# A change to a kernel

A Trainium2 kernel in Tile. Each change is traced through the code before it is run; then its result is given, and at the end why.

## The inputs

From the reference program:

~~~python
D_MODEL = 1024
BATCH = 1
SEQ = 512
DEPTH = 2
GRID_W = 64
CTX_LEN = 256
EPS = 1e-6
NA_HEAD_DIM = 64
NA_HEADS = D_MODEL // (2 * NA_HEAD_DIM)
NA_WIN_ROWS = 8
NA_WIN_COLS = 16
NA_W = NA_HEADS * NA_HEAD_DIM
GDN_HEAD_DIM = 128
GDN_HEADS = D_MODEL // (2 * GDN_HEAD_DIM)
GDN_W = GDN_HEADS * GDN_HEAD_DIM
GDN_CONV = 5
GDN_CHUNK = 64
EVEN_IN = 3 * NA_W + 4 * GDN_W + 4 * GDN_HEADS
EVEN_MIX = NA_W + GDN_W
MLA_V = 128
MLA_HEADS = D_MODEL // MLA_V
MLA_NOPE = 128
MLA_ROPE = 64
MLA_Q_RANK = 384
MLA_KV_RANK = 256
MLA_IN = MLA_Q_RANK + MLA_KV_RANK + MLA_ROPE
MLA_QBLOCK = 128
ROPE_THETA = 10000.0
PEER_KEYS = 128
PEER_EXPERTS = PEER_KEYS * PEER_KEYS
PEER_HEADS = 8
PEER_TOPK = 16
PEER_DKEY = 256
PEER_BLOCK = 128
N_EVEN = (DEPTH + 1) // 2
N_ODD = DEPTH // 2
kernel_name = 'hybrid_na_gdn_mla_peer_diffusion_trunk'
~~~

The reference program's inputs, by name, type and shape:

~~~text
x: float32 [1, 512, 1024]
c: float32 [1, 1024]
ctx: float32 [1, 256, 1024]
c_ctx: float32 [1024]
ada_w: float32 [2, 1024, 6144]
ada_b: float32 [2, 6144]
norm1_g: float32 [2, 1024]
norm2_g: float32 [2, 1024]
final_g: float32 [1024]
even_w_in: float32 [1, 1024, 3600]
even_conv_w: float32 [1, 5, 1536]
gdn_a_log: float32 [1, 2, 4]
gdn_dt_bias: float32 [1, 2, 4]
gdn_norm_g: float32 [1, 128]
na_rpb: float32 [1, 8, 15, 31]
even_w_out: float32 [1, 1024, 1024]
mla_w_in: float32 [1, 1024, 704]
mla_q_g: float32 [1, 384]
mla_kv_g: float32 [1, 256]
mla_w_uq: float32 [1, 384, 1536]
mla_w_ukv: float32 [1, 256, 2048]
mla_w_out: float32 [1, 1024, 1024]
peer_w_q: float32 [2, 1024, 2048]
peer_sub_keys: float32 [2, 8, 2, 128, 128]
peer_u: float32 [2, 16384, 1024]
peer_v: float32 [2, 16384, 1024]
~~~

## The kernel

This version passes the check below. Parts that the changes do not touch are left out, as marked.

~~~python
from contextlib import ExitStack, contextmanager
from itertools import chain, islice
import numpy as np
import concourse.bass as bass
import concourse.tile as tile
from concourse import mybir
F32 = mybir.dt.float32
BF16 = mybir.dt.bfloat16
I32 = mybir.dt.int32
F32R = mybir.dt.float32r
U32 = mybir.dt.uint32
AF = mybir.ActivationFunctionType
ALU = mybir.AluOpType
AX = mybir.AxisListType
PSUM = bass.MemoryType.PSUM
P = 128
D = 1024
KD = 8
NX = 512
# ... lines 20 to 22 left out
NLEV = 7
FILL = range(P - 20, P)
ND = 3
# ... lines 26 to 32 left out
class Trunk:
# ... lines 34 to 36 left out
        self.I = ins
# ... lines 38 to 45 left out
    def banks(self, name, rot, acc=0, side=0):
        with self.tc.tile_pool(name=name + "_ps", bufs=1, space=PSUM) as p:
            old, self.psum = getattr(self, "psum", None), (p, rot, acc, side)
            yield
            self.psum = old
    def ps(self, name):
        p, rot = self.psum[:2]
        return p.tile([P, 512], F32, tag="ps", name=name, bufs=rot)
    def acc(self, name):
        return self.psum[0].tile([P, 512], F32, tag="acc", name=name, bufs=self.psum[2])
    def side(self, name):
        return self.psum[0].tile([P, 512], F32, tag="side", name=name, bufs=self.psum[3])
    def mm(self, out, lhsT, rhs, start=True, stop=True):
        self.nc.tensor.matmul(out, lhsT, rhs, start=start, stop=stop)
    def tr(self, out, in_):
        self.nc.tensor.transpose(out, in_, self.ident)
# ... lines 62 to 86 left out
    def rsqrt(self, pool, a, n, name, mul=1.0):
        nc = self.nc
        v = pool.tile([P, n], F32, tag="rs_v", name=name + "_v")
        nc.vector.tensor_scalar(v, a, mul, EPS, op0=ALU.mult, op1=ALU.add)
        y = pool.tile([P, n], F32, tag="rs_y", name=name + "_y")
        nc.scalar.activation(y, v, AF.Sqrt)
        nc.vector.reciprocal(y, y)
        t = pool.tile([P, n], F32, tag="rs_t", name=name + "_t")
        nc.vector.tensor_mul(t, y, y)
        nc.vector.tensor_mul(t, t, v)
        nc.vector.tensor_scalar(t, t, -0.5, 1.5, op0=ALU.mult, op1=ALU.add)
        r = pool.tile([P, n], F32, tag="rs_r", name=name + "_r")
        nc.vector.tensor_mul(r, y, t)
        return r
# ... lines 101 to 121 left out
    def ada(self, pool, layer, groups, ps):
        nc = self.nc
        for g in groups:
            nm = f"{layer}{g}"
            acc = ps("ada_ps" + nm)
# ... lines 127 to 149 left out
    def ada_cols(self, layer):
        self.cols = self.rowpool.tile([P, 4, P], F32, tag="cols", name="cols")
        with self.tc.tile_pool(name=f"ac{layer}", bufs=1) as pool:
# ... lines 153 to 161 left out
    def bcast(self, pool, layer, g, half, s, name, tag, **kw):
        t = pool.tile([P, D], F32, tag=tag, name=name, **kw)
        for c in range(2):
            r = 64 * half + 32 * c + s
            self.nc.sync.dma_start(t[:, c * 512:(c + 1) * 512],
                                   self.rowd[layer][g][r:r + 1, :].to_broadcast([P, 512]))
        return t
    def ssq(self, pool, xs, nm):
        nc = self.nc
        s = pool.tile([P, len(xs)], F32, tag="ssq", name=nm + "_ssq")
        for i, x in enumerate(xs):
            j = pool.tile([P, x.shape[-1]], BF16, tag="sqj", name=nm + f"_sqj{i}")
            nc.scalar.activation(j, x, AF.Square, accum_out=s[:, i:i + 1])
        return s
    def norm1(self, xs, s, hT, nm):
        nc = self.nc
        n = len(xs)
        with self.tc.tile_pool(name=nm + "_n1", bufs=1, side="right") as tp:
            xs = self.load_x(tp, xs, nm + "_x")
# ... lines 181 to 194 left out
    def tokmaj(self, w, cols, hT, t, name, kt=KD):
# ... lines 196 to 212 left out
        for i, (s, w, _) in enumerate(parts):
# ... lines 214 to 227 left out
    def na(self, hT, n, s, yT, nm):
# ... lines 229 to 232 left out
        with ExitStack() as st:
# ... lines 234 to 237 left out
            kTs, vts, accs, prs, pTs, bias = {}, {}, {}, {}, {}, {}
# ... lines 239 to 262 left out
            def scores(hp, t, a):
                h = 2 * hp + a
                nq = nm + f"_{h}_{t}"
                q = qp2[hp % 2][:, a, t * P:(t + 1) * P]
                sp = self.ps(nq + "_s")
# ... lines 268 to 286 left out
            def values(hp, t):
                if t == 0:
                    accs[hp] = self.acc(nm + f"_pv{hp}")
                acc = accs[hp]
# ... lines 291 to 305 left out
            a4 = st.enter_context(self.tc.tile_pool(name=nm + "_na4", bufs=4, side="right"))
# ... lines 307 to 349 left out
        gc, ge, be = tl("_gc"), tl("_ge"), tl("_be")
# ... lines 351 to 369 left out
    def gdn_proj(self, hT, n, c1, w2, nm):
# ... lines 371 to 385 left out
        def conv(i):
# ... lines 387 to 404 left out
            for a in range(2):
                dst = cv[a] if kind == 2 else data[hp]["qT" if kind == 0 else "kT"][:, a, :]
# ... lines 407 to 410 left out
        def turn(i):
            hp, kind = items[i]
            for a in range(2):
                src, sq = cvs.pop((i, a))
                self.tick(src, 4)
                if kind < 2:
                    for t in range(nt):
                        o = t * 8 + kind * 4 + 2 * hp + a
                        self.mm(ss[:, o:o + 1], sq[:, t * P:(t + 1) * P], self.ones[:, 0:1])
                if kind > 0:
                    pt = self.ps(nm + f"_tt{i}{a}")
                    for t in range(nt):
                        self.tr(pt[:, t * P:(t + 1) * P], src[:, t * P:(t + 1) * P])
                    self.evac(data[hp]["kt" if kind == 1 else "vt"][:, :, a, :],
                              pt[:, :n].rearrange("p (t d) -> p t d", d=P))
        def gate(hp, w):
# ... lines 427 to 456 left out
    def gdn(self, data, G, n, s, yT, nm):
        with ExitStack() as st:
            c1 = st.enter_context(self.tc.tile_pool(name=nm + "_gc1", bufs=1, side="right"))
# ... lines 460 to 468 left out
    def gdn_stream(self, dat, G, n, s, hp, oa, c1, nm):
# ... lines 470 to 477 left out
        for step in range(nt):
# ... lines 479 to 482 left out
            first = s == 1 and step == 0
# ... lines 484 to 522 left out
            for lev in range(1, NLEV):
# ... lines 524 to 533 left out
                last = lev == NLEV - 1
# ... lines 535 to 541 left out
                else:
# ... lines 543 to 545 left out
                    for i, (d, a, h, ts) in enumerate(probs):
                        self.tr(px[:, sl(i)], X[:, d, a])
                    nc.scalar.copy(Y, V4(px))
            bv, bk, ke, qd = Bt, Pm, T, eR
            for d in range(2):
                t = tt[d]
                hs = slice(2 * hp, 2 * hp + 2)
# ... lines 553 to 556 left out
            yield
            if not first:
                wk = X
                pw = self.ps(na + "pw")
                for i, (d, a, h, ts) in enumerate(probs):
# ... lines 562 to 564 left out
            for i, (d, a, h, ts) in enumerate(probs):
                self.mm(pu[:, sl(i)], Y[:, d, a], bv[:, d, a], stop=first)
                if not first:
                    self.mm(pu[:, sl(i)], wk[:, d, a], S[:, d, a], start=False)
            u = A
            nc.scalar.copy(u, V4(pu))
            yield
            po = self.ps(na + "po")
            for i, (d, a, h, ts) in enumerate(probs):
                if not first:
                    self.mm(po[:, sl(i)], qd[:, d, a], S[:, d, a], stop=False)
                self.mm(po[:, sl(i)], PT[:, d, a], u[:, d, a], start=first)
            for d in range(2):
                src = V4(po)[:, d]
                if step < nt // 2:
                    nc.scalar.copy(oa[:, tt[d]], src)
                else:
                    nc.vector.tensor_add(oa[:, tt[d]], oa[:, tt[d]], src)
            if not (s == 0 and step == nt - 1):
                pS = self.ps(na + "pS")
                for i, (d, a, h, ts) in enumerate(probs):
                    self.mm(pS[:, sl(i)], ke[:, d, a], u[:, d, a])
                if first:
                    nc.vector.tensor_copy(S, V4(pS))
                else:
                    for i, (d, a, h, ts) in enumerate(probs):
                        nc.vector.scalar_tensor_tensor(S[:, d, a], S[:, d, a], G["be"][:, tt[d], d, h:h + 1],
                                                       pS[:, sl(i)], op0=ALU.mult, op1=ALU.add)
            yield
    def gdn_out(self, oa, gz, rq, n, hp, yT, c1, nm):
# ... lines 595 to 602 left out
        for _ in range(2):
            nc.vector.tensor_mul(S3(ss), S3(ss), rq)
        r = self.rsqrt(c1, ss, nt * 2, nm + "_on", 1.0 / (128 * 128))
        nc.vector.scalar_tensor_tensor(S3(r), S3(r), 128.0 ** -0.5, rq, op0=ALU.mult, op1=ALU.mult)
        for t in range(nt):
            for a in range(2):
                nc.vector.scalar_tensor_tensor(oa[:, t, a], oa[:, t, a], r[:, 2 * t + a:2 * t + a + 1],
                                               gz[:, t, a], op0=ALU.mult, op1=ALU.mult)
        for a in range(2):
            p = self.ps(nm + f"_oT{a}")
            for t in range(nt):
                self.tr(p[:, t * P:(t + 1) * P], oa[:, t, a])
            self.evac(yT[:, 4 + 2 * hp + a, :], p[:, :n])
    def out_proj(self, yT, w, layer, s, xs, dst, nm, xT, nd):
        nc = self.nc
# ... lines 618 to 626 stand in the diff
                                      .rearrange("(k p) n -> p k n", p=P))
# ... lines 628 to 654 stand in the diff
                for g in range(2):
                    p = self.ps(nm + f"_o{t}h2T{g}")
                    for kb in range(4):
                        self.tr(p[:, kb * P:(kb + 1) * P], h[:, (4 * g + kb) * P:(4 * g + kb + 1) * P])
                    d = lambda q: q[:, 4 * g:4 * g + 4, t * P:(t + 1) * P]
# ... lines 660 to 670 stand in the diff
        nt = len(xs)
        n = nt * P
        R = dict(bufs=1, side="right")
# ... lines 674 to 680 stand in the diff
                    hT = hp_.tile([P, KD, n], F32, name=nm + "_hT")
                    self.norm1(xs, s, hT, nm)
                    yield
                    yield from self.na(hT, n, s, yT, nm)
                    gd = gst.enter_context(tc.tile_pool(name=nm + "_gd", bufs=1))
                    with tc.tile_pool(name=nm + "_gp", bufs=4, side="right") as w2:
                        data, G = self.gdn_proj(hT, n, gd, w2, nm)
                self.gdn(data, G, n, s, yT, nm)
            xT = open_xT()
            out += xT
            self.out_proj(yT, self.I["even_w_out"], 0, s, xs, dst, nm, xT, nd)
    def odd_mixer(self, xs, cs, dst, open_xT, gathered):
        nc = self.nc
        w_in, w_uq, w_ukv = self.I["mla_w_in"], self.I["mla_w_uq"], self.I["mla_w_ukv"]
        scale = 192.0 ** -0.5
        NK = NX + NC_
        with ExitStack() as st:
# ... lines 698 to 704 stand in the diff
            pool = qst.enter_context(self.tc.tile_pool(name="mla", bufs=1, side="right"))
            kr = self.pair(pool, [P, NK], "kr", "kr")
            ckvT = self.pair(pool, [P, 2, NK], "ckvT", "ckvT")
            with ExitStack() as ist:
                ip, hc, hx, ht = [ist.enter_context(self.tc.tile_pool(name=q, bufs=1))
                                  for q in ("mla_in", "mla_hc", "mla_hx", "mla_ht")]
                i2 = ist.enter_context(self.tc.tile_pool(name="mla_in2", bufs=2))
                qg = ip.tile([P, 3], F32, name="qg")
                nc.sync.dma_start(qg, self.I["mla_qg"])
                nc.vector.tensor_scalar_mul(qg, qg, scale)
# ... lines 715 to 723 left out
                def rope(dst, src, cols, nme):
                    n = cols.stop - cols.start
# ... lines 726 to 728 left out
                    nc.vector.tensor_mul(t, p[:, :n], sin[:, cols])
                    nc.gpsimd.tensor_mul(src, src, cos[:, cols])
                    nc.vector.tensor_add(dst, src, t)
                qp = qst.enter_context(self.tc.tile_pool(name="mla_q", bufs=1, side="right"))
                qn = qp.tile([P, 8, NX], F32, name="qn")
                qr = qp.tile([P, 4, NX], F32, name="qr")
                hTx = hx.tile([P, KD, ND * P], F32, name="m_hTx")
                def part(s, hp, nt, off, hT):
# ... lines 737 to 741 left out
                    for lo, w_ in segs:
                        wt = self.load_w(w_in, lo, w_, nm + f"_wi{lo}")
                        for t in range(nt):
                            p = self.tokmaj(wt, w_, hT, t, nm + f"_pi{lo}_{t}")
# ... lines 746 to 748 left out
                    yield
                    qo = off - NC_
                    cols = slice(qo, qo + n)
                    jobs = [(384, 640, 2, ckvT, kvg, off)]
                    if not s:
                        jobs.append((0, 384, 3, cqT, qg, qo))
                    for lo, hi, nb, dstT, gain, o in jobs:
                        r = self.rsqrt(hp, self.ssq(hp, [q[:, lo - f0:hi - f0] for q in p_sb], nm + f"_r{lo}"), nt,
# ... lines 757 to 760 left out
                    for t in range(nt):
                        kk = i2.tile([P, 2, 64], F32, tag="krt", name=nm + f"_krt{t}", bufs=3)
                        nc.vector.tensor_copy(kk, p_sb[t][:, 640 - f0:704 - f0].unsqueeze(1).to_broadcast([P, 2, 64]))
                        kks.append(kk)
                    yield
                    p = self.ps(nm + "_krp")
                    for t in range(nt):
                        self.tr(p[:, t * P:(t + 1) * P], kks[t].rearrange("p a b -> p (a b)"))
# ... lines 769 to 773 left out
                    for lo, hi, nb, dstT, gain, o in jobs:
                        for b in range(nb):
                            p = self.ps(nm + f"_cT{lo}_{b}")
# ... lines 777 to 788 left out
                    for c in range(2):
                        wt = self.load_w(w_uq, 1024 + c * 256, 256, nm + f"_wuqr{c}", kt=3)
# ... lines 791 to 799 left out
                    for c in range(4):
                        wt = self.load_w(w_uq, c * 256, 256, nm + f"_wuq{c}", kt=3)
# ... lines 802 to 807 left out
                nxt = lambda g: next(g, None)
# ... lines 809 to 818 left out
                self.drain()
# ... lines 820 to 828 left out
            with self.tc.tile_pool(name="mla_at", bufs=2) as ap, self.tc.tile_pool(name="mla_a4", bufs=3) as a4:
                kns, vts, accs, prs, pTs, ws, qns, qrs = [{} for _ in range(8)]
# ... lines 831 to 858 left out
                def scores(h, t):
                    nq = f"mq{h}_{t}"
# ... lines 861 to 904 left out
            xT = open_xT()
            self.out_proj(yT, self.I["mla_w_out"], 1, 0, xs, dst, "m", xT, ND)
        return xT
    def peer_route(self, layer, nm, xT, nd, fill=None, beside=iter(())):
        nc = self.nc
        n = xT[0].shape[-1]
        nt = n // P
        res = []
        xh, xl = xT
        with ExitStack() as st:
            pool = st.enter_context(self.tc.tile_pool(name=nm + "_pr", bufs=1))
            p2 = st.enter_context(self.tc.tile_pool(name=nm + "_pr2", bufs=2))
# ... lines 917 to 919 left out
            gate = [pool.tile([P, 8, 16], F32, name=nm + f"_gate{t}") for t in range(nt)]
            order = list(range(nd, nt)) + list(range(nd))
            c1 = st.enter_context(self.tc.tile_pool(name=nm + "_prc", bufs=1))
            c2 = st.enter_context(self.tc.tile_pool(name=nm + "_prc2", bufs=2))
            def half(t, g):
                hs = slice(4 * g, 4 * g + 4)
                return self.combine(c1, c2, V[t], Iu[t], ex[t], gate[t], hs, nm + f"_c{t}{g}")
            with ExitStack() as qst:
                w3 = qst.enter_context(self.tc.tile_pool(name=nm + "_prw", bufs=2))
                if fill:
                    fill()
                q2 = qst.enter_context(self.tc.tile_pool(name=nm + "_prq", bufs=2))
                def query(fg):
                    sk = q2.tile([P, 4, P], F32, tag="sk", name=nm + f"_sk{fg}")
                    nc.sync.dma_start(sk, self.I["peer_sk"][layer, :, fg * 4:fg * 4 + 4, :])
                    qy = q2.tile([P, 4, n], F32, tag="qy", name=nm + f"_qy{fg}")
                    for j in range(4):
                        f = fg * 4 + j
                        raw, wh, wl = [w3.tile([P, KD, P], dt, tag=tag, name=nm + f"_{tag}{f}")
                                       for tag, dt in (("wq", F32), ("wqh", F32R), ("wql", F32R))]
                        nc.sync.dma_start(raw, self.I[f"peer_w_q{layer}"][:, f * P:(f + 1) * P]
                                          .rearrange("(k p) n -> p k n", p=P))
                        nc.scalar.copy(wh, raw)
                        self.pump(nc.gpsimd.tensor_sub(wl, raw, wh), 0)
                        p = self.ps(nm + f"_qy{fg}{j}")
                        for k in range(KD):
                            self.mm(p[:, :n], wh[:, k, :], xh[:, k, :], start=(k == 0), stop=False)
                            self.mm(p[:, :n], wh[:, k, :], xl[:, k, :], start=False, stop=False)
                            self.mm(p[:, :n], wl[:, k, :], xh[:, k, :], start=False, stop=(k == KD - 1))
                        nc.scalar.copy(qy[:, j, :], p[:, :n])
                        aside(1)
                    return qy, sk
                def choose(fg, qy, sk):
                    for t in order:
                        p = self.ps(nm + f"_s{fg}_{t}")
                        for j in range(4):
                            self.mm(p[:, j * P:(j + 1) * P], qy[:, j, t * P:(t + 1) * P], sk[:, j, :])
                        sc = q2.tile([P, 4, P], F32, tag="sc", name=nm + f"_sc{fg}_{t}", bufs=4)
                        nc.scalar.copy(sc, p.rearrange("p (j k) -> p j k", k=P))
# ... lines 959 to 962 left out
                first = []
                def aside(k):
                    while k and first:
                        if next(first[0], 0) == 0:
                            first.pop(0)
                        else:
                            k -= 1
                for fg in range(4):
# ... lines 971 to 973 left out
                    if fg == 1:
                        first += [half(t, 0) for t in order]
                aside(1 << 20)
            def chosen(t):
                yield from half(t, 1)
                e, gt = [q.rearrange("p h k -> p (h k)") for q in (ex[t][:, 0], ex[t][:, 1])], \
                    gate[t].rearrange("p h k -> p (h k)")
                if t >= nd:
                    idx = self.ipool.tile([P, P], I32, tag="idx", name=nm + f"_idx{t}", bufs=2)
# ... lines 983 to 989 stand in the diff
                        self.tr(p[:, q * P:(q + 1) * P], src)
                    picks[t] = c2.tile([P, 3, P], F32, tag="picks", name=nm + f"_picks{t}")
                    nc.vector.tensor_copy(picks[t], p[:, :3 * P].rearrange("p (q t) -> p q t", t=P))
                yield
            picks = {}
            if not nd:
                weave(chain(*[chosen(t) for t in order]), beside)
                return res
            with self.tc.tile_pool(name=nm + "_pg", bufs=2) as g2:
                for t in order[:nt - nd + 1]:
                    weave(chosen(t))
                for t in range(nd):
                    weave(self.peer_gates(g2, picks, t, nm), *([chosen(t + 1)] if t + 1 < nd else []))
        return res
# ... lines 1004 to 1011 left out
    def combine(self, pool, p2, V, Iu, ex, gate, hs, nm):
# ... lines 1013 to 1026 left out
        for h in range(n):
            self.top16(p2, comb[:, h, :], ct[:, h, :], ci[:, h, :], 112, nm + f"_{h}")
            yield
        gt = gate[:, hs]
# ... lines 1031 to 1036 left out
        u = lambda tag, dt=I32: pool.tile([P, n * 16], dt, tag=tag, name=nm + tag)
        c = ci.rearrange("p h k -> p (h k)").bitcast(I32)
# ... lines 1039 to 1044 left out
        nc.vector.tensor_scalar(jm, c, 64, 12, op0=ALU.is_lt, op1=ALU.mult)
# ... lines 1046 to 1048 left out
        If = pool.tile([P, 2 * n, 16], BF16, tag="If", name=nm + "_If")
# ... lines 1050 to 1052 left out
        for q, sel in ((0, isel), (1, jsel)):
# ... lines 1054 to 1057 left out
            yield
# ... lines 1059 to 1061 left out
            yield
    def peer_gather(self, xs, dst, routes, s, layer, nm):
        self.queue.append(self.gather_slots(xs, dst, routes, s, layer, nm))
    def pump(self, anchor, k):
# ... lines 1066 to 1068 left out
        self.owed -= k
        while k and self.queue:
            if next(self.queue[0], None) is None:
                self.queue.pop(0)
            else:
                k -= 1
    def drain(self):
        self.pump(None, 1 << 20)
    def gather_slots(self, xs, dst, routes, s, layer, nm):
        nc, tc = self.nc, self.tc
# ... lines 1079 to 1088 stand in the diff
                    self.after(d, self.anchor)
            wait.append((r, use))
            if len(wait) > lag:
                finish(d)
        def finish(d=None):
# ... lines 1094 to 1133 stand in the diff
        self.tc.add_manual_dep(ins.ins, first.ins.name,
                               mybir.DependencyInfo(mybir.DependencyClass.NoSync, mybir.DependencyReason.DATA),
                               reason="pace")
    def tick(self, src, k):
        if not self.queue:
            return
        t = self.gpool.tile([P, 1], F32, tag="tick", name="tick", bufs=2)
        self.pump(self.nc.gpsimd.tensor_copy(t, src[:, 0:1]), k)
    def peer_gates(self, pool, picks, t, nm):
        nc = self.nc
# ... lines 1144 to 1149 left out
        for g in range(4):
            go = pool.tile([P, P, 32], F32, tag="go", name=nm + f"_go{t}{g}")
            for q in range(8):
                t0 = g * 32 + q * 4
                ts = slice(t0, t0 + 4)
                nq = nm + f"{t}_{t0}"
                i2 = pool.tile([P, 4, P], F32, tag="i2", name=nq + "_i2", bufs=4)
                nc.vector.tensor_tensor(i2, pk[:, 1, ts].unsqueeze(2).to_broadcast([P, 4, P]),
                                        self.iota.unsqueeze(1).to_broadcast([P, 4, P]), op=ALU.is_equal)
                o1 = pool.tile([P, P, 4], BF16, tag="o1", name=nq + "_o1", bufs=4)
                nc.vector.tensor_tensor(o1, self.iotam, pb[:, ts].unsqueeze(1).to_broadcast([P, P, 4]),
                                        op=ALU.is_equal)
                i1 = pool.tile([P, 4, P], F32, tag="i1", name=nq + "_i1", bufs=4)
# ... lines 1163 to 1167 left out
                p = self.side(nq + "_pg")
                for e in range(4):
                    self.mm(p[:, e * P:(e + 1) * P], i2[:, e, :], i1[:, e, :])
                nc.scalar.copy(go[:, :, q * 4:q * 4 + 4], p.rearrange("p (e i) -> p i e", e=4))
                if q % 2:
                    yield
            nc.sync.dma_start(self.gdram[4 * t + g], go)
    def expert_scores(self, pool, b, xT, layer, nm, ps):
        nc = self.nc
        n = ND * P
        ur = pool.tile([P, D], F32, tag="ur", name=nm + f"_ur{b}")
        nc.sync.dma_start(ur, self.I[f"peer_uT{layer}"][b])
        uh = pool.tile([P, KD, P], F32R, tag="uh", name=nm + f"_uh{b}")
        ul = pool.tile([P, KD, P], F32R, tag="ul", name=nm + f"_ul{b}")
        uv = ur.rearrange("p (k e) -> p k e", e=P)
        nc.scalar.copy(uh, uv)
        anchor = nc.gpsimd.tensor_sub(ul, uv, uh)
        def go():
            sp = ps(nm + f"_sp{b}")
            for k in range(KD):
                self.mm(sp[:, :n], uh[:, k, :], xT[0][:, k, :n], start=(k == 0), stop=False)
                self.mm(sp[:, :n], uh[:, k, :], xT[1][:, k, :n], start=False, stop=False)
                self.mm(sp[:, :n], ul[:, k, :], xT[0][:, k, :n], start=False, stop=(k == KD - 1))
            ge = pool.tile([P, n], F32, tag="ge", name=nm + f"_ge{b}")
            nc.scalar.activation(ge, sp[:, :n], AF.Gelu)
            return ge
        return go, anchor
    def peer_dense(self, xs, xT, up, layer, nm, done):
        nc = self.nc
        n = ND * P
        with ExitStack() as st:
            r3 = st.enter_context(self.tc.tile_pool(name=nm + "_dr", bufs=2))
            acc = [[self.acc(nm + f"_acc{t}{h}") for h in range(2)] for t in range(ND)]
            gbs = {}
            def load(b):
                if b in FILL:
                    ge = r3.tile([P, n], F32, tag="gel", name=nm + f"_gel{b}")
                    nc.sync.dma_start(ge, self.gedram[FILL.index(b)])
                    go = lambda: ge
                else:
                    go, anchor = self.expert_scores(up, b, xT, layer, nm, self.ps)
                vr = r3.tile([P, D], F32, tag="vr", name=nm + f"_vr{b}")
                nc.sync.dma_start(vr, self.I[f"peer_v{layer}"][b * P:(b + 1) * P, :])
                if b % 4 == 0:
                    gb = r3.tile([P, 4 * ND, 4, 32], F32, tag="gb", name=nm + f"_gb{b}")
                    nc.sync.dma_start(gb, self.gdram[:, :, b:b + 4, :].rearrange("g p i t -> p g i t"))
                    gbs[b // 4] = gb
                vh = r3.tile([P, D], F32R, tag="vh", name=nm + f"_vh{b}", bufs=3)
                vl = r3.tile([P, D], F32R, tag="vl", name=nm + f"_vl{b}", bufs=3)
                nc.scalar.copy(vh, vr)
# ... lines 1218 to 1221 left out
                self.pump(anchor, self.rate[layer] if b not in FILL else 2)
                return go, vh, vl
            def gated(b, ge):
# ... lines 1225 to 1229 left out
                nc.scalar.copy(ah, a)
                nc.vector.tensor_sub(al, a, ah)
                return ah, al
            def apply(b, ah, al, vh, vl):
                f, l = b == 0, b == P - 1
                for t in range(ND):
                    ts = slice(t * P, (t + 1) * P)
                    for h in range(2):
                        hs = slice(h * 512, (h + 1) * 512)
                        self.mm(acc[t][h], ah[:, ts], vh[:, hs], start=f, stop=False)
                        self.mm(acc[t][h], ah[:, ts], vl[:, hs], start=False, stop=False)
                        self.mm(acc[t][h], al[:, ts], vh[:, hs], start=False, stop=l)
# ... lines 1242 to 1251 left out
            if layer:
                self.drain()
            with self.tc.tile_pool(name=nm + "_dg", bufs=1) as tp:
                g2 = self.bcast(tp, layer, 2, 1, 0, nm + "_dg2", "g2")
                for t in range(ND):
                    x = tp.tile([P, D], F32, tag="x", name=nm + f"_dx{t}", bufs=3)
                    nc.sync.dma_start(x, xs[t])
                    for h in range(2):
                        hs = slice(h * 512, (h + 1) * 512)
                        y = tp.tile([P, 512], F32, tag="y", name=nm + f"_dy{t}{h}", bufs=2)
# ... lines 1262 to 1268 stand in the diff
                with self.tc.high_priority(offset=-LATER // 2):
# ... lines 1270 to 1277 stand in the diff
    def build(self):
        nc, tc, I = self.nc, self.tc, self.I
        with ExitStack() as st:
            self.cpool = st.enter_context(tc.tile_pool(name="const", bufs=1))
            self.rowpool = st.enter_context(tc.tile_pool(name="rows", bufs=1))
            dpool = st.enter_context(tc.tile_pool(name="dram", bufs=1, space=bass.MemoryType.DRAM))
            self.gdram = dpool.tile([4 * ND, P, P, 32], F32, name="gdram")
            self.rowd = [[dpool.tile([P, 512], F32, name=f"row{l}{g}") for g in range(3)] for l in range(2)]
            self.ipool = st.enter_context(tc.tile_pool(name="gath", bufs=1, side="right"))
            self.gedram = dpool.tile([len(FILL), P, ND * P], F32, name="gedram")
# ... lines 1288 to 1290 left out
            c1, c2 = self.stream("c1", 2), self.stream("c2", 2)
            x1, x2, x3, x4 = [self.stream(f"x{j}", 4) for j in range(1, 5)]
            x0, y0 = ExitStack(), ExitStack()
            with ExitStack() as l0:
                e = l0.enter_context(tc.tile_pool(name="even", bufs=1, side="right"))
# ... lines 1296 to 1309 left out
                def opener(st, name, n, first=lambda: None):
                    def f():
                        first()
                        p = st.enter_context(tc.tile_pool(name=name, bufs=1))
                        return [p.tile([P, KD, n], F32R, name=name + str(j)) for j in range(2)]
                    return f
                with ExitStack() as cst:
                    with self.banks("cm", 5, 2, 1):
                        ast = ExitStack()
                        ap = ast.enter_context(tc.tile_pool(name="ada", bufs=1))
                        weave(self.ada(ap, 0, (0,), self.ps))
                        self.ada_cols(0)
                        self.aside += [self.ada(ap, 0, (1, 2), self.side), self.ada(ap, 1, (0, 1, 2), self.side)]
                        xT = []
                        weave(self.even_mixer(src[0], c1, 1, "c", opener(cst, "cp_xT", NC_, ast.close), 0, xT))
                    self.dump("c_mix", c1[0])
                    xT0 = xT
                    xT = []
# ... lines 1328 to 1341 stand in the diff
            with self.banks("om", 6, 2):
                xT = self.odd_mixer(x2, c2, x3, opener(y0, "yp_xT", NX), rows.close)
            self.dump("x_mla", x3[0])
            fg = {}
            def last(pool, t, x):
                if t in (0, ND):
                    fg[0] = pool.tile([P, D], F32, name=f"fg{t}")
                    nc.sync.dma_start(fg[0], I["final_g"])
                r = self.rsqrt(pool, self.ssq(pool, [x], f"fin{t}"), 1, f"fin{t}", 1.0 / D)
                o = pool.tile([P, D], F32, tag="o", name=f"o{t}", bufs=2)
# ... lines 1352 to 1358 stand in the diff
                    x = p3.tile([P, D], F32, tag="x", name=f"fx{t}")
                    nc.sync.dma_start(x, x4[t])
                    last(p3, t, x)
def constants():
    i, j = np.arange(P)[:, None], np.arange(P)[None, :]
    f = np.float32
    cum = np.stack([i <= j, i >= j], 1).astype(f)
    end = np.stack([i > j, i < j], 1).astype(f)
    neg = np.where(np.stack([i >= j, i <= j], 1), 0.0, NEG).astype(f)
    lev = []
    for l in range(NLEV):
        b = 1 << l
        lower = (i // (2 * b) == j // (2 * b)) & (i % (2 * b) >= b) & (j % (2 * b) < b)
        lev.append(np.stack([lower.T, lower], 1))
# ... lines 1373 to 1395 left out
def layouts(i):
# ... lines 1397 to 1400 left out
    cc = np.zeros((P, KD, 32), f)
    cc[:, :, 0] = a["c"][0].reshape(KD, P).T
    cc[:, :, 1] = a["c_ctx"].reshape(KD, P).T
# ... lines 1404 to 1455 left out
~~~

## The check

Each version is built for the chip and then run in the instruction-level simulator with its race detector on. The run must end, and the outputs must be finite and agree with the reference within bounds. A version can fail by a data race, a semaphore race, a deadlock, NaN or inf, wrong values, a read of memory that it has not written, or a refusal by the build. The simulator fills memory that was never written with NaN and refuses most reads of bytes that still belong to an earlier tile. Tile gives a tile its slot at its first write; tiles of one tag take their slots in the order in which the code first writes them, while other ready work may be reordered; a deadlock over slots is found when the kernel is built. The race detector takes semaphore waits and drains, with what follows from them, as order. Queue order serves between TensorE's matmuls and transposes, except in the row-tile case below; on another engine it does not order a compute instruction's write after an earlier compute instruction's read, whatever the distance. It also counts as data races, when nothing orders them, two engines on one PSUM bank and 32-partition quadrant, reads included; two matmuls from different row tiles of one tiling mode into one bank and quadrant; and two Pool instructions in which different Q7 cores both read or both write the same 16 partitions, the cores being counted from each operand's start partition. A wait on an engine's compute instruction covers its earlier compute instructions. Most reads of SBUF or PSUM bytes last written under another tensor's name are refused, padding included.

## Change 1, to the kernel above

~~~diff
--- before.py
+++ after.py
@@ -618,9 +618,9 @@
         xh, xl = xT
         self.h2 = []
         with self.tc.tile_pool(name=nm + "_op", bufs=2, side="right") as tp:
-            wt = {}
-            for kh in range(2):
-                for c in range(2):
+            wt, x = {}, {}
+            for c in range(2):
+                for kh in range(2):
                     q = self.wpool.tile([P, KD, 256], F32, tag="w", name=nm + f"_wo{kh}{c}")
                     wt[kh, c] = q.rearrange("p k n -> p (k n)").rearrange("p (k n) -> p k n", n=512)
                     nc.sync.dma_start(wt[kh, c], w[kh * 512:(kh + 1) * 512, c * 512:(c + 1) * 512]
@@ -628,27 +628,29 @@
             g1 = self.bcast(tp, layer, 1, 0, s, nm + "_g1", "g1", bufs=1)
             G2 = self.bcast(tp, layer, 2, 0, s, nm + "_G2", "G2", bufs=1)
             SH2 = self.bcast(tp, layer, 1, 1, s, nm + "_SH2", "SH2", bufs=1)
-            def project(t):
+            def project(t, c):
                 nq = nm + f"_o{t}"
-                x = tp.tile([P, D], F32, tag="opx", name=nq + "x", bufs=3)
-                nc.sync.dma_start(x, xs[t])
-                for c in range(2):
-                    cs = slice(c * 512, (c + 1) * 512)
-                    p = self.ps(nq + f"p{c}")
-                    for k in range(KD):
-                        self.mm(p, yT[:, k, t * P:(t + 1) * P], wt[k // 4, c][:, k % 4, :],
-                                start=(k == 0), stop=(k == KD - 1))
-                    tmp = tp.tile([P, 512], F32, tag="optmp", name=nq + f"t{c}")
-                    nc.vector.tensor_mul(tmp, p, g1[:, cs])
-                    nc.gpsimd.tensor_add(x[:, cs], x[:, cs], tmp)
-                nc.sync.dma_start(dst[t], x)
-                r = self.rsqrt(tp, self.ssq(tp, [x], nq), 1, nq, 1.0 / D)
+                if c == 0:
+                    x[t] = tp.tile([P, D], F32, tag="opx", name=nq + "x", bufs=len(xs))
+                    nc.sync.dma_start(x[t], xs[t])
+                cs = slice(c * 512, (c + 1) * 512)
+                p = self.ps(nq + f"p{c}")
+                for k in range(KD):
+                    self.mm(p, yT[:, k, t * P:(t + 1) * P], wt[k // 4, c][:, k % 4, :],
+                            start=(k == 0), stop=(k == KD - 1))
+                tmp = tp.tile([P, 512], F32, tag="optmp", name=nq + f"t{c}")
+                nc.vector.tensor_mul(tmp, p, g1[:, cs])
+                nc.gpsimd.tensor_add(x[t][:, cs], x[t][:, cs], tmp)
+            def norm(t):
+                nq = nm + f"_o{t}"
+                nc.sync.dma_start(dst[t], x[t])
+                r = self.rsqrt(tp, self.ssq(tp, [x[t]], nq), 1, nq, 1.0 / D)
                 if t < nd:
                     h = tp.tile([P, D], F32, tag="h", name=nq + "h")
                 else:
                     h = self.ipool.tile([P, D], F32, tag="h2", name=nq + "h2", bufs=2)
                     self.h2.append(h)
-                nc.vector.scalar_tensor_tensor(h, x, r, G2, op0=ALU.mult, op1=ALU.mult)
+                nc.vector.scalar_tensor_tensor(h, x[t], r, G2, op0=ALU.mult, op1=ALU.mult)
                 nc.gpsimd.tensor_add(h, h, SH2)
                 return h
             def turn(t, h):
@@ -660,11 +662,14 @@
                     pv = p.rearrange("p (k t) -> p k t", t=P)
                     nc.scalar.copy(d(xh), pv)
                     nc.vector.tensor_sub(d(xl), pv, d(xh))
-            h = project(0)
-            for t in range(1, len(xs)):
-                nxt = project(t)
-                turn(t - 1, h)
-                h = nxt
+            for t in range(len(xs)):
+                project(t, 0)
+            h = None
+            for t in range(len(xs)):
+                project(t, 1)
+                if h is not None:
+                    turn(t - 1, h)
+                h = norm(t)
             turn(len(xs) - 1, h)
     def even_mixer(self, xs, dst, s, nm, open_xT, nd, out):
         tc = self.tc
@@ -674,7 +679,7 @@
         with ExitStack() as st:
             yp = st.enter_context(tc.tile_pool(name=nm + "_y", **R))
             yT = yp.tile([P, KD, n], F32, name=nm + "_yT")
-            self.wpool = st.enter_context(tc.tile_pool(name=nm + "_w", bufs=4, side="right"))
+            self.wpool = st.enter_context(tc.tile_pool(name=nm + "_w", bufs=4 if s else 3, side="right"))
             with ExitStack() as gst:
                 with ExitStack() as hst:
                     hp_ = hst.enter_context(tc.tile_pool(name=nm + "_h", **R))
@@ -698,7 +703,7 @@
             mc = st.enter_context(self.tc.tile_pool(name="mla_c", bufs=1, side="right"))
             hTc = mc.tile([P, KD, NC_], F32, name="m_hTc")
             self.norm1(cs, 1, hTc, "mc")
-            self.wpool = st.enter_context(self.tc.tile_pool(name="mla_w", bufs=4, side="right"))
+            self.wpool = st.enter_context(self.tc.tile_pool(name="mla_w", bufs=3, side="right"))
             yp = st.enter_context(self.tc.tile_pool(name="mla_y", bufs=1, side="right"))
             yT = yp.tile([P, 8, NX], F32, name="yT1")
             qst = st.enter_context(ExitStack())
@@ -983,7 +988,15 @@
                     nc.vector.scalar_tensor_tensor(idx, e[0], 128.0, e[1], op0=ALU.mult, op1=ALU.add)
                     gk = self.ipool.tile([P, P], F32, tag="gate", name=nm + f"_gk{t}", bufs=2)
                     nc.gpsimd.tensor_copy(gk, gt)
-                    res.append((self.h2[t - nd], idx, gk))
+                    idxT = None
+                    if not nd:
+                        f = c2.tile([P, P], F32, tag="idxf", name=nm + f"_idxf{t}")
+                        nc.vector.tensor_copy(f, idx)
+                        p = self.ps(nm + f"_idxT{t}")
+                        self.tr(p[:, :P], f)
+                        idxT = self.ipool.tile([P, P], I32, tag="idxT", name=nm + f"_idxT{t}", bufs=2)
+                        nc.vector.tensor_copy(idxT, p[:, :P])
+                    res.append((self.h2[t - nd], idx, gk, idxT))
                 else:
                     p = self.ps(nm + f"_pk{t}")
                     for q, src in enumerate((*e, gt)):
@@ -1079,10 +1092,10 @@
         U, Vt = self.I[f"peer_u{layer}"], self.I[f"peer_v{layer}"]
         gp = self.gpool
         later = lambda: tc.high_priority(offset=-LATER)
-        lag, wait = 4, []
+        lag, wait = 3, []
         def row(tab, idx, j, name, use):
             with later():
-                r = gp.tile([P, D], F32, tag="row", name=name, bufs=6)
+                r = gp.tile([P, D], F32, tag="row", name=name, bufs=7)
                 d = nc.gpsimd.indirect_dma_start(out=r, out_offset=None, in_=tab,
                                                  in_offset=bass.IndirectOffsetOnAxis(ap=idx[:, j:j + 1], axis=0))
                 if self.anchor is not None:
@@ -1094,40 +1107,94 @@
             r, use = wait.pop(0)
             with later():
                 i = use(r)
-                if d is not None:
+                if d is not None and i is not None:
                     self.after(i, d)
+        def store(t, acc, name):
+            g2 = self.bcast(gp, layer, 2, 1, s, name + "g2", "row", bufs=7)
+            x = gp.tile([P, D], F32, tag="row", name=name + "x", bufs=7)
+            nc.sync.dma_start(x, xs[t])
+            for c, a in enumerate(acc):
+                cs = slice(c * 512, (c + 1) * 512)
+                nc.vector.tensor_mul(g2[:, cs], a, g2[:, cs])
+                nc.vector.tensor_add(x[:, cs], x[:, cs], g2[:, cs])
+            nc.sync.dma_start(dst[t], x)
         def u_use(h2, act, j, t):
             def use(u):
                 junk = gp.tile([P, D], BF16, tag="junk", name=nm + f"_jk{t}_{j}")
                 return nc.vector.scalar_tensor_tensor(junk, u, 1.0, h2, op0=ALU.mult, op1=ALU.mult,
                                                       accum_out=act[:, j:j + 1])
             return use
+        def weights(act, gate):
+            nc.scalar.activation(act, act, AF.Gelu)
+            nc.vector.tensor_mul(act, act, gate)
         def v_use(act, gate, acc, j, t):
             def use(v):
                 if j == 0:
-                    nc.scalar.activation(act, act, AF.Gelu)
-                    nc.vector.tensor_mul(act, act, gate)
+                    weights(act, gate)
                     i = nc.vector.tensor_scalar_mul(acc, v, act[:, 0:1])
                 else:
                     i = nc.vector.scalar_tensor_tensor(acc, v, act[:, j:j + 1], acc, op0=ALU.mult, op1=ALU.add)
                 if j == P - 1:
-                    g2 = self.bcast(gp, layer, 2, 1, s, nm + f"_g2{t}", "row", bufs=6)
-                    nc.vector.tensor_mul(acc, acc, g2)
-                    x = gp.tile([P, D], F32, tag="row", name=nm + f"_gx{t}", bufs=6)
-                    nc.sync.dma_start(x, xs[t])
-                    nc.vector.tensor_add(acc, x, acc)
-                    nc.sync.dma_start(dst[t], acc)
+                    store(t, [acc[:, 0:512], acc[:, 512:]], nm + f"_s{t}")
                 return i
             return use
-        for t, (h2, idx, gate) in enumerate(routes):
-            act = gp.tile([P, P], F32, tag="act", name=nm + f"_act{t}", bufs=2)
+        def token_use(act, gate, r, g, t):
+            def use(v):
+                bank = lambda q: self.vps.tile([P, 512], F32, tag="v", name=nm + f"_{q}{t}", bufs=2)
+                if r == g == 0:
+                    weights(act, gate)
+                    p = bank("at")
+                    self.tr(p[:, :P], act)
+                    aT[t] = gp.tile([P, 4, 32], F32, tag="aT", name=nm + f"_aT{t}")
+                    nc.scalar.copy(aT[t], p[:, :P].rearrange("p (g r) -> p g r", r=32))
+                    accs[t] = [bank(f"va{c}") for c in range(2)]
+                rows.append(v)
+                if g < 3:
+                    return None
+                w = cols[r % len(cols)]
+                first = nc.gpsimd.tensor_copy(w[:, :, 31], aT[t][:, :, r])
+                for c in range(2):
+                    for q, v in enumerate(rows):
+                        nc.tensor.matmul(accs[t][c][32 * q:32 * q + 32, :], w[:, q, 31 - r:63 - r],
+                                         v[:, c * 512:(c + 1) * 512], start=(r == 0), stop=(r == 31))
+                rows.clear()
+                if r == 31:
+                    store(t, accs[t], nm + f"_s{t}")
+                return first
+            return use
+        def of_u(t):
+            h2, idx = routes[t][:2]
             for j in range(P):
-                row(U, idx, j, nm + f"_u{t}_{j}", u_use(h2, act, j, t))
+                row(U, idx, j, nm + f"_u{t}_{j}", u_use(h2, acts[t], j, t))
                 yield True
-            acc = gp.tile([P, D], F32, tag="acc", name=nm + f"_acc{t}")
+        def of_v(t):
+            _, idx, gate, idxT = routes[t]
+            if idxT is None:
+                acc = gp.tile([P, D], F32, tag="acc", name=nm + f"_acc{t}")
             for j in range(P):
-                row(Vt, idx, j, nm + f"_v{t}_{j}", v_use(act, gate, acc, j, t))
+                if idxT is None:
+                    row(Vt, idx, j, nm + f"_v{t}_{j}", v_use(acts[t], gate, acc, j, t))
+                else:
+                    r, g = j // 4, j % 4
+                    row(Vt, idxT, 32 * g + r, nm + f"_v{t}_{j}", token_use(acts[t], gate, r, g, t))
                 yield True
+        acts = [gp.tile([P, P], F32, tag="act", name=nm + f"_act{t}", bufs=2) for t in range(len(routes))]
+        if routes[0][3] is None:
+            for t in range(len(routes)):
+                yield from of_u(t)
+                yield from of_v(t)
+        else:
+            aT, accs, rows = {}, {}, []
+            cols = [gp.tile([P, 4, 63], F32, name=nm + f"_cols{q}") for q in range(3)]
+            for q in cols:
+                nc.gpsimd.memset(q, 0.0)
+            yield from of_u(0)
+            for t in range(1, len(routes)):
+                a, b = of_v(t - 1), of_u(t)
+                for _ in range(P // 4):
+                    yield from islice(a, 4)
+                    yield from islice(b, 4)
+            yield from of_v(len(routes) - 1)
         while wait:
             finish()
     def after(self, ins, first):
@@ -1262,7 +1329,7 @@
                         nc.vector.tensor_mul(y, acc[t][h], g2[:, hs])
                         nc.vector.tensor_add(x[:, hs], x[:, hs], y)
                     done(tp, t, x)
-    def peer_x(self, xs, dst, xT, layer, nm, done):
+    def peer_x(self, xs, dst, xT, layer, nm, done, vst):
         with ExitStack() as st:
             up = st.enter_context(self.tc.tile_pool(name=nm + "_du", bufs=2))
             def fill():
@@ -1270,8 +1337,11 @@
                     for i, b in enumerate(FILL):
                         go, _ = self.expert_scores(up, b, xT, layer, nm, self.acc)
                         self.nc.scalar.dma_start(self.gedram[i], go())
-            with self.banks(nm + "r", 4, 2, 2):
+            with self.banks(nm + "r", *((3,1,2) if vst else (4, 2, 2))):
                 r = self.peer_route(layer, nm, xT, ND, fill=fill)
+            self.drain()
+            if vst:
+                vst.close()
             with self.banks(nm + "d", 2, 6):
                 self.peer_gather(xs[ND:], dst[ND:], r, 0, layer, nm)
                 self.peer_dense(xs[:ND], xT, up, layer, nm, done)
@@ -1328,14 +1398,15 @@
                     mixer = self.even_mixer(src[1], x1, 0, "x", opener(x0, "xp_xT", NX), ND, xT)
                     with self.banks("cr", 8):
                         r = self.peer_route(0, "cp", xT0, 0, beside=islice(mixer, 3))
-                rows = ExitStack()
+                rows, vst = ExitStack(), ExitStack()
+                self.vps = vst.enter_context(tc.tile_pool(name="vps", bufs=1, space=PSUM))
                 self.gpool = rows.enter_context(tc.tile_pool(name="rows0", bufs=1))
                 self.peer_gather(c1, c2, r, 1, 0, "cp")
-                with self.banks("xm", 6, 2):
+                with self.banks("xm", 5, 1):
                     weave(mixer)
                     self.ada_cols(1)
                 self.dump("x_mix", x1[0])
-            self.peer_x(x1, x2, xT, 0, "xp", lambda _, t, x: nc.sync.dma_start(x2[t], x))
+            self.peer_x(x1, x2, xT, 0, "xp", lambda _, t, x: nc.sync.dma_start(x2[t], x), vst)
             x0.close()
             self.dump("c_l0", c2[0])
             self.dump("x_l0", x2[0])
@@ -1352,7 +1423,7 @@
                 nc.vector.scalar_tensor_tensor(o, x, r, fg[0], op0=ALU.mult, op1=ALU.mult)
                 nc.sync.dma_start(self.out[t * P:(t + 1) * P, :], o)
             self.gpool = y0.enter_context(tc.tile_pool(name="rows1", bufs=1))
-            self.peer_x(x3, x4, xT, 1, "yp", last)
+            self.peer_x(x3, x4, xT, 1, "yp", last, None)
             y0.close()
             with tc.tile_pool(name="fin3", bufs=1) as p3:
                 for t in range(ND, 4):
~~~

### Trace

1. The hunks, in order.
- `out_proj` weights: loop order becomes c outer, kh inner; four tiles of tag "w", `[P, KD, 256]` fp32.
- `project(t, c)` and `norm(t)` split; tag "opx" gets `bufs=len(xs)`; all `c == 0` passes precede all `c == 1` passes.
- `wpool` goes to 3 slots for the x mixer and for `mla_w`.
- `chosen`: for `nd == 0`, adds `idxf`, a transpose in "ps", and `idxT` (ipool, 2 slots).
- `gather_slots`: `lag` 3, tag "row" 7 slots, new `store`, `weights`, `token_use`, `aT`, `cols`, PSUM tag "v" with 2 slots, interleaved `of_u` and `of_v`.
- `peer_x`: route banks (3,1,2) when `vst` is given, then `drain` and `vst.close()`.
- `build`: PSUM pool `vps`; "xm" banks (5,1).

2. Four "w" tiles on three slots. The load order is (kh,c) = (0,0), (1,0), (0,1), (1,1). The fourth load needs the slot of a finished tile. `wt[0, 0]` is read only by `project(t, 0)` at k = 0..3, for t = 0..3. Do those matmuls need anything behind the fourth load? The `g1` broadcast and the `x[t]` loads are written after it, but the matmuls read only `yT` and `wt`. The x mixer has 5 "ps" banks and the odd mixer 6, so the four banks of `project(0..3, 0)` fit without a release. `wt[0, 0]` is then freed with no cycle. With "opx" at `len(xs)` slots, no `x[t]` waits on a later `norm`. Other users of `wpool` go through `load_w`, which is left out.

3. `idxT`. `idx` holds `e[0]*128 + e[1]`, at most 16383, exact in fp32. `f` is fp32 in SBUF, the transpose writes fp32 to PSUM, and VectorE reads `p[:, :P]` into I32 in SBUF. Every operand is legal. The context stream has two tiles (`self.stream("c1", 2)`), matching `bufs=2`.

4. PSUM totals. During "xm": `vps` 2 + 5 + 1 = 8 banks. During "xpr": 2 + 3 + 1 + 2 = 8. `vst.close()` runs before "xpd" takes 2 + 6 = 8. Does one "acc" slot suffice in `na`? `accs[hp]` is allocated at `t == 0` of each head pair, and the evacuation lines are left out. The three totals sit at the limit and none exceeds it.

5. The arithmetic of `token_use`. `idxT[:, 32*g + r]` holds the 128 experts of token 32g + r, one per partition. `aT[:, g, r]` holds their weights. In `cols`, only column 31 is written after the memset, and the window `31 - r:63 - r` puts it at local column r. At r = 0 the window is 31:63, at r = 15 it is 16:48, at r = 31 it is 0:32. So output partition 32q + r receives that token's sum and the other 31 receive zeros. The Trainium skill, "PSUM — Partial Sum Buffer", states that groups in different quadrants of one bank are independent, so the four `start=(r == 0)` matmuls do not clear each other's bits. All four contract over 128 partitions from partition 0, so they are column tiles of one row tile. The values come out right.

6. Pool neighbours. The memset of `cols[q]` and the later `tensor_copy(w[:, :, 31], ...)` both start at partition 0, so each Q7 core writes its own 16 partitions in both; `aT` also starts at partition 0.

7. Tag "v" has 2 slots and each t writes three tiles: "at", `va0`, `va1`. For t = 0, "at" is written by the transpose, read by the ScalarE copy into `aT[0]` and freed; `va0` and `va1` then take the two slots at their first matmuls. For t = 1, "at" needs a slot, which `store(0, ...)` frees by reading `accs[0]`. `aT` shares one tag across t; its last reader for t = 0 is the copy at r = 31, which precedes the write for t = 1. This chain closes only if `store(0, ...)` can complete.

8. Tag "row", steady state. Each `row` call appends one entry and finishes the entry three places older. The sequence for two routes is U0 (128 rows), then 32 groups of four V0 rows and four U1 rows, then V1 (128 rows). V rows with g < 3 stay in `rows` until g = 3. First group: v0..v3, then u0 finishes v1, u1 finishes v2, u2 finishes v3. At that point v0..v3 and u0..u2 are live, 7 tiles, and the matmuls free four before u3. A middle group is identical. In the pure V1 run, the g = 3 use fires on writing the third row of the next group: 4 + 3 = 7 again. The count fits exactly.

9. `store(0, ...)` in the last interleaved group. v127 is finished after u126 is written, with u124, u125 and u126 still in `wait`. The four V rows are freed by their matmuls. `g2` and `x` take two of those slots, 5 live. If slots come from a free pool, as steps 7 and 8 need no more than, nothing waits on later code. If slots rotate in first-write order, `g2` follows u126 and takes the slot seven writes back, v124, and `x` takes that of v125; both are freed by the r = 31 matmuls. u127 takes the slot of v126. Either way the store proceeds.

10. Does interleaving order `acts[1]` properly? Its last column comes from the use of u127. V1 row 0 is finished at V1 row 3; u125, u126 and u127 are finished at V1 rows 0, 1, 2 in turn, all earlier in the code. `weights(act, gate)` therefore reads 128 written columns. `store(1, ...)` runs in the closing `finish()` loop with no other rows live.

11. The non-token path, one route for the x stream: `store(0, [acc[:, 0:512], acc[:, 512:]])` computes `x + acc*g2` in row tiles. VectorE takes at most one PSUM input in either path.

12. The matmul operands themselves. `accs[t][c][32*q:32*q+32, :]` starts at partition 0, 32, 64 and 96 for q = 0..3. The Trainium skill, "TensorE: Matmul & The Clock Gate", gives 0/32/64/96 as tile positions taken from the output's start partition, so q = 3 is among the stated positions; its remark on an unsupported quadrant 3 concerns the `xbus_sel` table, a field that trn2 moved off the matmul. `lhsT` is fp32 with 32 columns at a 4-byte offset, `rhs` is 512 wide, one bank.

13. The pacing edges. `self.after(i, d)` puts the Pool copy `first` behind the current gather `d`. That gather needs its slot before the matmuls run: with 7 slots, u2 is the seventh live tile and has one. In rotation it takes the slot seven writes back, a U row already consumed. In the pure V run the slot seven back is the previous group's g = 3 row, whose matmuls depend only on an earlier gather. No cycle forms. `finish()` passes `d=None`, and `i is not None` covers g < 3.

14. Lifetimes and space. `vps` closes after the new `self.drain()`, so every context gather is traced inside it. SBUF gains 4 KiB for "row", 4 KiB for "opx" at four tiles, about 3 KiB for `cols`, 0.5 KiB for `aT` and 1 KiB for `idxT`; each x-side `wpool` loses 8 KiB. The full total cannot be formed from the printed lines.

15. Weighing. No step reached a fault on the printed lines. The riskiest new access is the gather into tag "row" while four V rows are held and `first` is paced behind it; `lag, wait = 3, []` with `bufs=7` closes it at exactly seven live tiles. Next come the fourth "w" load on three slots, closed by the `project(t, 0)` loop running first, and the single "acc" bank in `na`, whose lines are left out. A slot deadlock or lack of SBUF space remains possible, neither certain. The forecast is that the version passes.

Verdict before the run: it passes the check (chance of passing: 57 in 100).

### Result

The version passed the check.

## Why change 1 passed

A near version deadlocked:

~~~text
DeadlockException: Deadlock detected!
Tile cp_u1_3_5881 (needed by I-5884, InstDMACopy from kernel.py::1099) is waiting for a slot of tag 'row' of pool 'rows0' (bufs=7); all of that tag's slots are held by cp_u1_0_5832, cp_u1_1_5844, cp_u1_2_5848, cp_v0_0_5767, cp_v0_1_5773, cp_v0_2_5820, cp_v0_3_5826.
Tile xp_gb8_15130 (needed by I-15131, InstDMACopy from kernel.py::1280) is waiting for a slot of tag 'gb' of pool 'xp_dr' (bufs=2); all of that tag's slots are held by xp_gb0_14503, xp_gb4_14804.
[cut]
~~~

From that version to this one:

~~~diff
--- before.py
+++ after.py
@@ -1093,5 +1093,5 @@
         gp = self.gpool
         later = lambda: tc.high_priority(offset=-LATER)
-        lag, wait = 4, []
+        lag, wait = 3, []
         def row(tab, idx, j, name, use):
             with later():
~~~

The tightest place is tag "row" in `gather_slots`. The rule comes from the code: `token_use` keeps four V rows in `rows` until the `g = 3` use issues their matmuls. That use fires only once `lag` further rows have been written (`if len(wait) > lag: finish(d)`), and `self.after(i, d)` puts its Pool copy `first` behind the newest gather. Live tiles at that moment are 4 + `lag`. With `lag, wait = 3, []` that is 7, equal to `bufs=7`: in the first interleaved group v0..v3 and u0..u2 hold the slots, the matmuls behind u2 free four, and u3 proceeds.

The near version has `lag` 4 and needs 8. Its message shows `cp_u1_3_5881` waiting, with the slots held by `cp_v0_0` to `cp_v0_3` and `cp_u1_0` to `cp_u1_2`. The V rows are freed by matmuls that read the column `first` writes, and `first` is paced behind the gather of u1_3. The use of u1_0 is paced behind the next gather, v0_4, so no U row frees a slot either. The "gb" line is likely a later wait behind the same stall.

The earlier kernel ran `lag` 4 on 6 slots because each row was freed by its own use: 5 live. Tile finds this deadlock while building, so no program results. The pass settles nothing about the chip (not run).

The trace in hindsight. Step 8 decided it, with step 13: seven live tiles, the same seven that the near version's message lists. No step's numbers are false. Steps 2 (`load_w`), 4 (the evacuation in `na`) and 14 (the SBUF total) rested on left-out lines; the pass settles all three: three "w" slots, one "acc" bank and the SBUF space suffice. It also settles that the build accepts matmul outputs starting at partition 96 (step 12) and that `store` finds its two slots (step 9), whichever slot rule applies. The aside on `xbus_sel` in step 12 was an inference; chip behaviour there is not run.

To carry over. When a change makes a delayed consumer hold several tiles of one tag until the last of a group is used, and a pacing edge puts that use behind the newest write, count the live tiles at that use as group size plus the delay and compare with `bufs`.
